# One transformer block: four token mixers, gated FFN, gated embedding, final norm

A Trainium2 kernel in Tile, and a series of changes to it. Each change is traced through the code, then its result is given.

`run` walks a list of `steps`: `load_slab` brings a weight slab into a `raw` slot, up to two slabs ahead, and splits it into a high and a low F32R part, and `body` multiplies it with split activations on the Tensor engine. Sums collect in the six `mm` banks, with `start` only on the first product of each bank, and an `evac` function reads each bank on the Scalar and Vector engines. Smaller work such as convolutions, pooling and norm statistics is queued by `defer` and `fill` and emitted by `pump` between slabs. Temporaries come from rings of fixed size (`short`, `duo`, `long_duo`, `wide`), in which a tile takes a slot at its first write and returns it after its last access. The framework derives every semaphore from the order in which the code reads and writes tiles.

## The inputs

The reference program's inputs, by name, type and shape:

~~~text
x: float32 [1, 256, 2048]
p: float32 [1, 1, 256, 256]
norm_mix_g: float32 [1, 2048]
w_in: float32 [1, 2048, 4096]
sgu_ln_g: float32 [1, 4, 128]
sgu_ln_b: float32 [1, 4, 128]
sgu_w: float32 [1, 4, 128, 128]
sgu_b: float32 [1, 4, 128]
sc_conv_w: float32 [1, 3, 512]
cf_conv_w: float32 [1, 31, 512]
cf_conv_b: float32 [1, 512]
cf_ln_g: float32 [1, 512]
cf_ln_b: float32 [1, 512]
pool_w: float32 [1, 4, 128, 128]
pool_scale: float32 [1, 512]
w_out: float32 [1, 2048, 2048]
norm_ffn_g: float32 [1, 2048]
w_gate: float32 [1, 2048, 5632]
w_up: float32 [1, 2048, 5632]
w_down: float32 [1, 5632, 2048]
norm_ple_g: float32 [1, 2048]
w_ple_gate: float32 [1, 2048, 2048]
w_ple_proj: float32 [1, 256, 2048]
final_norm_g: float32 [2048]
~~~

## The kernel

This version passes the check below.

~~~python
from collections import deque
from contextlib import ExitStack
import concourse.bass as bass
import concourse.tile as tile
from concourse import mybir
from concourse.masks import make_identity
from concourse._compat import with_exitstack
F32 = mybir.dt.float32
F32R = mybir.dt.float32r
I32 = mybir.dt.int32
AF = mybir.ActivationFunctionType
ALU = mybir.AluOpType
P = 128
T = 256
TT = T // P
D = 2048
KD = D // P
GW = 512
HEADS = 4
CONF = 31
PLE = 256
EPS = 1e-6
POOLS = (2, 4, 8, 16)
PADC = CONF - 1
PADP = 16
FFN_CUTS = (3, 3, 3, 2)
AHEAD = 2
X_SQUARES = 3
CONV_DVE = 8
BUDGET = 2.8
BUDGET_OUT = 2.8
OVERDRAFT = 2.0
WARM = 9
_SECTIONS = (
    ("g_mix", 16), ("g_ffn", 16), ("g_ple", 16), ("g_fin", 16),
    ("cf_b", 4), ("cf_g", 4), ("cf_lb", 4), ("pool_s", 4), ("sgu_g", 4),
    ("sc_w", 12), ("cf_w", 4 * CONF),
)
_AT, _n = {}, 0
for _name, _w in _SECTIONS:
    _AT[_name] = _n
    _n += _w
NPAR = _n
@with_exitstack
def trunk(ctx: ExitStack, tc: tile.TileContext, xT, pT, par, w_in, sgu_wT, sgu_lb, sgu_b,
          pool_w, w_out, w_gate, w_up, w_down, w_pg, w_pp, g_last, outT, out_last):
    nc = tc.nc
    PS = bass.MemoryType.PSUM
    const = ctx.enter_context(tc.tile_pool(name="const", bufs=1))
    hp_ = ctx.enter_context(tc.tile_pool(name="resid", bufs=1))
    asp = ctx.enter_context(tc.tile_pool(name="asp", bufs=28))
    rawp = ctx.enter_context(tc.tile_pool(name="rawp", bufs=3))
    wsp = ctx.enter_context(tc.tile_pool(name="wsp", bufs=3))
    work = ctx.enter_context(tc.tile_pool(name="work", bufs=1))
    mm = ctx.enter_context(tc.tile_pool(name="mm", bufs=6, space=PS))
    aux = ctx.enter_context(tc.tile_pool(name="aux", bufs=2, space=PS))
    def act(out, in_, func=AF.Copy, bias=0.0, scale=1.0):
        nc.scalar.activation(out, in_, func, bias=bias, scale=scale)
    def tt(out, a, b, op):
        nc.vector.tensor_tensor(out=out, in0=a, in1=b, op=op)
    def ts(out, a, s1, op0, s2=None, op1=ALU.bypass):
        nc.vector.tensor_scalar(out=out, in0=a, scalar1=s1, scalar2=s2, op0=op0, op1=op1)
    def stt(out, a, s, b, op0, op1):
        nc.vector.scalar_tensor_tensor(out=out, in0=a, scalar=s, in1=b, op0=op0, op1=op1)
    def short():
        return work.tile([P, T], F32, tag="short", name="short", bufs=9)
    def duo(pad=PADP):
        return work.tile([P, 2, PADP + T], F32, tag="duo", name="duo", bufs=5)[:, :, PADP - pad:]
    def long_duo(pad=0):
        t = work.tile([P, 2, PADC + T], F32, tag="long_duo", name="long_duo", bufs=6)
        return t[:, :, PADC - pad:]
    def both(row):
        return row.rearrange("p (a t) -> p a t", a=1).broadcast_to([P, 2, T])
    def wide():
        return work.tile([P, 512], F32, tag="wide", name="wide", bufs=4)
    def bank():
        return mm.tile([P, 512], F32, tag="mm", name="ps_mm")
    def wk(tag, n=T, bufs=2):
        return work.tile([P, n], F32, tag=tag, name=tag, bufs=bufs)
    def split(src, scale=None):
        a = asp.tile([P, 2, T], F32R, tag="a", name="a")
        hi = a[:, 0, :]
        if scale is None:
            act(hi, src)
            tt(a[:, 1, :], src, hi.bitcast(F32), ALU.subtract)
        else:
            act(hi, src, scale=scale)
            stt(a[:, 1, :], src, scale, hi.bitcast(F32), ALU.mult, ALU.subtract)
        return a
    def rsqrt(v, n, tag, a=None):
        y = wk(tag + "y", n)
        q = wk(tag + "q", n)
        if a is None:
            a = wk(tag + "a", n)
            ts(y.bitcast(I32), v.bitcast(I32), -0.5, ALU.mult, float(0x5F3759DF), ALU.add)
            ts(a, v, -0.5, ALU.mult)
        else:
            ts(y.bitcast(I32), a.bitcast(I32), -0.5, ALU.mult,
               float(0x5F3759DF - 2 ** 30 - 2 ** 22), ALU.add)
        for _ in range(3):
            if n > TT:
                tt(q, y, y, ALU.mult)
                tt(q, q, a, ALU.mult)
            else:
                for i in range(n):
                    c = slice(i, i + 1)
                    stt(q[:, c], y[:, c], a[:, c], y[:, c], ALU.mult, ALU.mult)
            stt(y, q, 1.5, y, ALU.add, ALU.mult)
        return y
    prm = const.tile([P, NPAR], F32, name="prm")
    g_mix = const.tile([P, KD], F32, name="g_mix")
    h4 = [hp_.tile([P, 4, T], F32, name=f"h{i}") for i in range(KD // 4)]
    h = [h4[k // 4][:, k % 4, :] for k in range(KD)]
    x_in = xT.rearrange("(k p) t -> p k t", p=P)
    def col(name, j):
        if name == "g_mix":
            return g_mix[:, j:j + 1]
        return prm[:, _AT[name] + j:_AT[name] + j + 1]
    nc.scalar.dma_start(out=g_mix, in_=par[:, _AT["g_mix"]:_AT["g_mix"] + KD])
    for k in range(2):
        nc.scalar.dma_start(out=h4[0][:, k:k + 1, :], in_=x_in[:, k:k + 1, :])
    ones = const.tile([P, P], F32, name="ones")
    nc.vector.memset(ones, 1.0)
    mean_of = const.tile([P, P], F32, name="mean_of")
    nc.gpsimd.memset(mean_of, 1.0 / GW)
    act(const.tile([P, 1], F32, name="warm"), ones[:, 0:1], AF.Sigmoid)
    ps_warm = aux.tile([P, 512], F32, tag="aux", name="ps_warm")
    for _ in range(WARM):
        nc.tensor.matmul(ps_warm[:, :P], ones, ones, start=True, stop=True)
    ident = const.tile([P, P], F32, name="ident")
    make_identity(nc, ident)
    ones_r = const.tile([P, P], F32R, name="ones_r")
    act(ones_r, ones)
    pp = [None] * KD
    def bcast_rows(col_tile, n=TT):
        dg = work.tile([P, 2, T], F32R, tag="dg", name="dg", bufs=1)
        for t in range(n):
            hi, lo = dg[:, 0, t * P:(t + 1) * P], dg[:, 1, t * P:(t + 1) * P]
            act(hi, ident, scale=col_tile[:, t:t + 1])
            stt(lo, ident, col_tile[:, t:t + 1], hi.bitcast(F32), ALU.mult, ALU.subtract)
        def rows():
            ps = aux.tile([P, 512], F32, tag="aux", name="ps_bc")[:, :n * P]
            nc.tensor.matmul(ps, ones_r, dg[:, 0, :n * P], start=True, stop=False)
            nc.tensor.matmul(ps, ones_r, dg[:, 1, :n * P], start=False, stop=True)
            return ps
        return rows
    def token_sums(x):
        ps = aux.tile([P, 512], F32, tag="aux", name="ps_sum")
        for t in range(TT):
            nc.tensor.matmul(ps[:, t:t + 1], x[:, t * P:(t + 1) * P], ones[:, 0:1],
                             start=True, stop=True)
        return ps[:, :TT]
    def rms(acc):
        v = wk("rv", TT)
        ts(v, token_sums(acc), 1.0 / D, ALU.mult, EPS, ALU.add)
        r_tok = rsqrt(v, TT, "rs")
        rows = bcast_rows(r_tok)
        def second():
            r = wk("r")
            act(r, rows())
            return r
        return r_tok, second
    def square(j, acc):
        if j == 0:
            act(acc, h[0], AF.Square)
        else:
            sq = short()
            act(sq, h[j], AF.Square)
            tt(acc, acc, sq, ALU.add)
    steps = []
    now, credit = [0], [0]
    bg, fill = [], deque()
    def load_slab(i, w, k0, nk, cols, hold=False):
        n = sum(c for _, c in cols)
        raw = rawp.tile([P, 4, 512], F32, tag="raw", name="raw")
        def load(s, e):
            src = w[(k0 + s) * P:(k0 + e) * P, :]
            if len(cols) == 1:
                c0 = cols[0][0]
                nc.sync.dma_start(
                    out=raw[:, s:e, :n],
                    in_=src.rearrange("(k p) n -> p k n", p=P)[:, :, c0:c0 + n])
            else:
                (c0, cn), b = cols[0], cols[0][0] // GW
                for k in range(s, e):
                    nc.sync.dma_start(
                        out=raw[:, k, :n].rearrange("p (b c) -> p b c", b=2),
                        in_=src[(k - s) * P:(k - s + 1) * P, :].rearrange("p (b c) -> p b c", c=GW)[
                            :, b:b + 2, c0 % GW:c0 % GW + cn])
        def load_x(s, e):
            nc.sync.dma_start(out=h4[i][:, s:e, :], in_=x_in[:, 4 * i + s:4 * i + e, :])
        if hold:
            load(0, nk)
            parts = []
            for s in range(nk):
                hi = asp.tile([P, 2, T], F32R, tag="a", name="hold_hi").rearrange("p a t -> p (a t)")
                lo = asp.tile([P, 2, T], F32R, tag="a", name="hold_lo").rearrange("p a t -> p (a t)")
                act(hi, raw[:, s, :])
                tt(lo, raw[:, s, :], hi.bitcast(F32), ALU.subtract)
                parts.append((hi, lo))
            return parts
        step = 1 if i == 0 else 2 if i < KD // 4 else nk
        for s in range(0, nk, step):
            load(s, s + step)
            if 4 * i + s > 1 and i < KD // 4:
                load_x(s, s + step)
        if i == 1:
            nc.sync.dma_start(out=prm, in_=par)
        hi = wsp.tile([P, 4, 512], F32R, tag="whi", name="whi")
        lo = wsp.tile([P, 4, 512], F32R, tag="wlo", name="wlo")
        some = 1 if i == 0 else 2 if i < KD // 4 else 4
        for s in range(0, nk, some):
            e = min(s + some, nk)
            act(hi[:, s:e, :n], raw[:, s:e, :n])
            if i < KD // 4:
                for k in range(4 * i + s, 4 * i + e):
                    xs.append(split(h[k], col("g_mix", k)))
            tt(lo[:, s:e, :n], raw[:, s:e, :n], hi[:, s:e, :n].bitcast(F32), ALU.subtract)
        parts = [(hi[:, j, :], lo[:, j, :]) for j in range(nk)]
        if X_SQUARES <= i < X_SQUARES + KD // 4:
            x = h4[i - X_SQUARES]
            for q in range(2):
                sq = sums1 if i == X_SQUARES and q == 0 else duo(0)
                act(sq, x[:, 2 * q:2 * q + 2, :], AF.Square)
                if sq is not sums1:
                    tt(sums1, sums1, sq, ALU.add)
            if i == X_SQUARES + 3:
                tt(acc1, sums1[:, 0, :], sums1[:, 1, :], ALU.add)
        return parts
    def defer(cost, fn, wait=0):
        bg.append((now[0] + wait, cost, fn))
    def pump(n):
        credit[0] += n
        while credit[0] > -OVERDRAFT:
            i = next((i for i, x in enumerate(bg) if x[0] <= now[0]), None)
            if i is not None:
                _, cost, fn = bg.pop(i)
            elif fill and credit[0] > 0:
                cost, fn = fill.popleft()
            else:
                credit[0] = min(credit[0], 0.0)
                return
            fn()
            credit[0] -= cost
    def spend(cost):
        credit[0] -= cost
    def flush():
        while bg or fill:
            now[0] += 0 if any(x[0] <= now[0] for x in bg) else 1
            pump(1e9)
        credit[0] = 0
    def group(w, cols, k0s, acts, evac, budget=0.0, hooks=None, wide_out=False, ms=None,
              halves=False):
        n = sum(c for _, c in cols) // P
        ps, begun = [], set()
        def body(i, k0, nk, parts):
            last = i == len(k0s) - 1
            if i == 0:
                ps.extend(bank() for _ in range(n if wide_out else n // 2))
            tiles = acts(i)
            def product(m, j, low, first=False, final=False):
                c, a = slice(m * P, (m + 1) * P), tiles[j]
                w = parts[j][low][:, c]
                if wide_out:
                    o, r = ((ps[m][:, T:], a[:, 0, :]) if low
                            else (ps[m], a.rearrange("p a t -> p (a t)")))
                    nc.tensor.matmul(o, w, r, start=first, stop=final)
                    return
                o = ps[m // 2][:, m % 2 * T:(m % 2 + 1) * T]
                nc.tensor.matmul(o, w, a[:, 0, :], start=first, stop=final and low == 1)
                if not low:
                    nc.tensor.matmul(o, w, a[:, 1, :], start=False, stop=final)
            order = list(ms or range(n))
            by_k = [(m, j) for j in range(nk) for m in order]
            by_m = [(m, j) for m in order for j in range(nk)]
            if halves and i == 0 and not last:
                todo = [(m, j, low) for ms_ in (order[:2], order[2:]) for low in (0, 1)
                        for j in range(nk) for m in ms_]
            elif not last:
                todo = [(m, j, low) for low in ((0, 1), (1, 0))[i % 2] for m, j in by_k]
            else:
                head = [(m, 0, 0) for m in order] if i == 0 else []
                todo = head + [(m, j, 1) for m, j in by_k]
                todo += [(m, j, 0) for m, j in by_m if (m, j, 0) not in head]
            for m, j, low in todo:
                b = m if wide_out else m // 2
                st = b not in begun
                begun.add(b)
                done = last and j == nk - 1 and not low
                product(m, j, low, st, done and (wide_out or m % 2 == 1))
                if done and wide_out:
                    evac(m, ps[m])
                elif done and m % 2:
                    evac(m // 2, ps[m // 2].rearrange("p (a t) -> p a t", a=2))
            for f in (hooks or {}).get(i, ()):
                f()
        for i, (k0, nk) in enumerate(k0s):
            steps.append(((w, k0, nk, cols), lambda p, i=i, k0=k0, nk=nk: body(i, k0, nk, p), budget))
    def paired(evac):
        held = {}
        def f(m, ps):
            p = m // 2
            if p not in held:
                held[p] = duo(0)
            z = held[p][:, m % 2, :]
            act(z, ps[:, T:])
            tt(z, ps[:, :T], z, ALU.add)
            spend(0.45)
            if m % 2:
                evac(p, held[p])
        return f
    def token_products(ps, t, tiles, parts, start, stop, x=slice(0, 512)):
        c = slice(t * P, (t + 1) * P)
        for j, (a, (whi, wlo)) in enumerate(zip(tiles, parts)):
            nc.tensor.matmul(ps, a[:, 0, c], whi[:, x], start=start and j == 0, stop=False)
            nc.tensor.matmul(ps, a[:, 0, c], wlo[:, x], start=False, stop=False)
            nc.tensor.matmul(ps, a[:, 1, c], whi[:, x], start=False,
                             stop=stop and j == len(tiles) - 1)
    def run():
        ready = deque()
        for i, (_, body, budget) in enumerate(steps):
            while len(ready) <= AHEAD and i + len(ready) < len(steps):
                slab = steps[i + len(ready)][0]
                ready.append(load_slab(i + len(ready), *slab) if slab else None)
            now[0] = i
            body(ready.popleft())
            pump(budget)
    xs = []
    acc1, sums1 = wk("acc", bufs=2), duo(0)
    full = [(i, 4) for i in range(0, KD, 4)]
    r1 = r1sq = r_tok1 = None
    small = {}
    def load_small():
        wm = const.tile([P, HEADS, P], F32, name="wmT")
        nc.sync.dma_start(out=wm, in_=sgu_wT.rearrange("h s t -> s h t"))
        lnb = wide().rearrange("p (h d) -> p h d", h=HEADS)
        nc.sync.dma_start(
            out=lnb, in_=sgu_lb.rearrange("(o h) d -> o h d", o=1).broadcast_to([P, HEADS, P]))
        bsb = const.tile([P, HEADS, P], F32, name="bsb")
        nc.sync.dma_start(
            out=bsb, in_=sgu_b.rearrange("(o h) d -> o h d", o=1).broadcast_to([P, HEADS, P]))
        plw = const.tile([P, HEADS, P], F32, name="plw")
        nc.sync.dma_start(out=plw, in_=pool_w.rearrange("g c d -> c g d"))
        nc.gpsimd.affine_select(out=wm, in_=wm, compare_op=ALU.is_ge, fill=0.0, base=0,
                                pattern=[[0, HEADS], [1, P]], channel_multiplier=-1)
        act(wm, wm, scale=0.5)
        rec = const.tile([P, PADP], F32, name="rec")
        nc.gpsimd.iota(rec, pattern=[[1, PADP]], base=1, channel_multiplier=0,
                       allow_small_or_imprecise_dtypes=True)
        nc.vector.reciprocal(out=rec, in_=rec)
        small.update(wm=wm, bsb=bsb, plw=plw, rec=rec)
        def bias():
            ps = aux.tile([P, 512], F32, tag="aux", name="ps_b").rearrange("p (h t) -> p h t", h=HEADS)
            for hd in range(HEADS):
                nc.tensor.matmul(ps[:, hd, :], lnb[:, hd, :], wm[:, hd, :], start=True, stop=True)
            stt(bsb, bsb, 0.5, ps, ALU.mult, ALU.add)
        defer(0.6, bias, 3)
    mix = [None] * KD
    sig_c, hc, cv2 = {}, {}, {}
    def evac_c(q):
        def f(p, ps):
            spend(0.9)
            z = duo(0)
            tt(z, ps, both(r1), ALU.mult)
            if p == 1:
                act(z, z, AF.Sigmoid)
                sig_c[q] = z
                return
            hc[q] = long_duo(PADC)
            nc.gpsimd.memset(hc[q][:, :, :PADC], 0.0)
            tt(hc[q][:, :, PADC:], z, sig_c[q], ALU.mult)
            fill.append((0.0, lambda: conv0(q)))
            for k in range(1, CONF):
                fill.append((0.6 if k % CONV_DVE else 0.8, lambda k=k: conv(q, k)))
        return f
    def conv0(q):
        cv2[q] = work.tile([P, 2, T], F32, tag="cv", name="cv", bufs=2)
        for a in range(2):
            i = 2 * q + a
            act(cv2[q][:, a, :], hc[q][:, a, :T], AF.Identity, bias=col("cf_b", i), scale=col("cf_w", i))
    def conv(q, k):
        by_act = k % CONV_DVE
        prod = duo(0) if by_act else None
        for a in range(2):
            i = 2 * q + a
            x, w = hc[q][:, a, k:k + T], col("cf_w", k * 4 + i)
            if by_act:
                act(prod[:, a, :], x, scale=w)
            else:
                stt(cv2[q][:, a, :], x, w, cv2[q][:, a, :], ALU.mult, ALU.add)
        if by_act:
            tt(cv2[q], cv2[q], prod, ALU.add)
        if k == CONF - 1 and q == 1:
            defer(0.6, c_mean, 1)
    def total(s, a, b):
        tt(s, a, b, ALU.add)
        tt(s[:, 0, :], s[:, 0, :], s[:, 1, :], ALU.add)
        return s[:, 0, :]
    def c_mean():
        t = total(duo(0), cv2[0], cv2[1])
        def rows():
            ps = aux.tile([P, 512], F32, tag="aux", name="ps_mean")[:, :T]
            nc.tensor.matmul(ps, mean_of, t, start=True, stop=True)
            return ps
        defer(1.4, lambda: c_centre(rows), 1)
    def c_centre(rows):
        mean = both(rows())
        sqs = []
        for q in range(2):
            tt(cv2[q], cv2[q], mean, ALU.subtract)
            sqs.append(duo(0))
            act(sqs[q], cv2[q], AF.Square)
        defer(1.5, lambda: c_var(sqs), 1)
    def c_var(sqs):
        v = wk("cvv", TT)
        ts(v, token_sums(total(sqs[0], *sqs)), 1.0 / GW, ALU.mult, EPS, ALU.add)
        rows = bcast_rows(rsqrt(v, TT, "rs"))
        defer(4.0, lambda: c_out(rows), 1)
    def c_out(rows):
        r = both(rows())
        for q in range(2):
            tt(cv2[q], cv2[q], r, ALU.mult)
            y, sg = duo(0), duo(0)
            for a in range(2):
                i = 2 * q + a
                act(y[:, a, :], cv2[q][:, a, :], AF.Identity, bias=col("cf_lb", i),
                    scale=col("cf_g", i))
            act(sg, y, AF.Sigmoid)
            tt(y, y, sg, ALU.mult)
            for a in range(2):
                mix[8 + 2 * q + a] = split(y[:, a, :])
    def gelu2(z, s, g):
        act(s, z, AF.Square)
        act(s, s, AF.Identity, bias=1.0, scale=0.044715)
        tt(s, s, z, ALU.mult)
        act(s, s, AF.Tanh, scale=0.7978845608028654)
        stt(g, s, 1.0, z, ALU.add, ALU.mult)
    xn = {}
    ps_v = []
    def group_v():
        def body(k0, parts):
            if k0 == 0:
                ps_v.extend(bank() for _ in range(TT))
            for j in range(4):
                for t in range(TT):
                    token_products(ps_v[t], t, xs[k0 + j:k0 + j + 1], parts[j:j + 1], k0 + j == 0,
                                   k0 + j == KD - 1)
        for k0 in range(0, KD, 4):
            steps.append(((w_in, k0, 4, [(GW, GW)]), lambda p, k0=k0: body(k0, p), 0.0))
    def evac_v():
        for t in range(TT):
            z = wide()
            act(z, ps_v[t], scale=r_tok1[:, t:t + 1])
            xn[t] = wide()
            gelu2(z, wide(), xn[t])
            defer(1.7, lambda t=t: v_stats(t), 1)
    def v_stats(t):
        st = wk("vst", HEADS * 6).rearrange("p (a s) -> p a s", s=6)
        mv = wk("vmv", HEADS * 2).rearrange("p (a s) -> p a s", s=2)
        for hd in range(HEADS):
            nc.vector.bn_stats(out=st[:, hd, :], in_=xn[t][:, hd * P:(hd + 1) * P])
        for hd in range(HEADS):
            nc.vector.bn_aggr(out=mv[:, hd, :], in_=st[:, hd, :])
        v = wk("vvar", HEADS)
        ts(v, mv[:, :, 1], 4 * EPS, ALU.add)
        rs = rsqrt(v, HEADS, "vr")
        nm = wk("vnm", HEADS)
        stt(nm, mv[:, :, 0], -1.0, rs, ALU.mult, ALU.mult)
        for hd in range(HEADS):
            c = slice(hd * P, (hd + 1) * P)
            act(xn[t][:, c], xn[t][:, c], AF.Identity, bias=nm[:, hd:hd + 1],
                scale=rs[:, hd:hd + 1])
    def evac_u(p, ps):
        spend(2.0)
        z, u = duo(0), long_duo()
        tt(z, ps, both(r1), ALU.mult)
        gelu2(z, duo(0), u)
        defer(2.0, lambda: sgu(p, u), 1)
    def sgu(p, u):
        sp = aux.tile([P, 512], F32, tag="aux", name="ps_sp").rearrange(
            "p (m a t) -> p m a t", m=2, a=TT)
        o = duo(0)
        for a in range(2):
            m = 2 * p + a
            for t in range(TT):
                nc.tensor.matmul(sp[:, a, t, :], xn[t][:, m * P:(m + 1) * P], small["wm"][:, m, :],
                                 start=True, stop=True)
        for a in range(2):
            m = 2 * p + a
            b3 = small["bsb"][:, m:m + 1, :].broadcast_to([P, TT, P])
            stt(o[:, a, :].rearrange("p (a t) -> p a t", a=TT), sp[:, a], col("sgu_g", m), b3,
                ALU.mult, ALU.add)
        tt(o, o, u, ALU.mult)
        for a in range(2):
            mix[2 * p + a] = split(o[:, a, :])
    hb, cb = {}, {}
    def evac_bh(p, ps):
        spend(0.6)
        hb[p] = long_duo()
        tt(hb[p], ps, both(r1sq), ALU.mult)
    def evac_bc(p, ps):
        spend(0.6)
        q = duo(2)
        nc.gpsimd.memset(q[:, :, :2], 0.0)
        tt(q[:, :, 2:], ps, hb[p], ALU.mult)
        def finish():
            cb[p] = long_duo()
            for a in range(2):
                c = cb[p][:, a, :]
                act(c, q[:, a, :T], scale=col("sc_w", 2 * p + a))
                for k in (1, 2):
                    stt(c, q[:, a, k:k + T], col("sc_w", 4 * k + 2 * p + a), c, ALU.mult, ALU.add)
            tt(cb[p], cb[p], both(r1), ALU.mult)
        defer(2.2, finish)
    def evac_bb(p, ps):
        spend(1.3)
        if p not in cb:
            flush()
        o = duo(0)
        tt(o, ps, cb[p], ALU.mult)
        for a in range(2):
            mix[4 + 2 * p + a] = split(o[:, a, :])
    def evac_d(p, ps):
        spend(0.6)
        z = duo()
        nc.gpsimd.memset(z[:, :, :PADP], 0.0)
        tt(z[:, :, PADP:], ps, both(r1), ALU.mult)
        defer(2.0 + p, lambda: pool(p, z))
    def pool(p, z):
        out = duo(0)
        for a in range(2):
            w, d, s = POOLS[2 * p + a], 1, z[:, a, :]
            sums = [duo()[:, 0, :], duo()[:, 0, :]] if w > 2 else []
            while d < w:
                last = 2 * d == w
                n = out[:, a, :] if last else sums[0]
                lo = PADP if last else 2 * d
                tt(n if last else n[:, lo:], s[:, lo:], s[:, lo - d:PADP + T - d], ALU.add)
                s, d = n, 2 * d
                sums.reverse()
            s = out[:, a, :]
            stt(s[:, :w], s[:, :w], float(w), small["rec"][:, :w], ALU.mult, ALU.mult)
            stt(s, s, 1.0 / w, z[:, a, PADP:], ALU.mult, ALU.subtract)
        def project():
            po = aux.tile([P, 512], F32, tag="aux", name="ps_po")
            for a in range(2):
                nc.tensor.matmul(po[:, a * T:(a + 1) * T], small["plw"][:, 2 * p + a, :],
                                 out[:, a, :], start=True, stop=True)
            for a in range(2):
                m = 2 * p + a
                mix[12 + m] = split(po[:, a * T:(a + 1) * T], col("pool_s", m))
        defer(0.8, project, 1)
    CA, CG = 5 * GW, 6 * GW
    x4 = lambda i: xs[4 * i:4 * i + 4]
    first = {}
    def stats_first():
        nonlocal r_tok1
        r_tok1, first["second"] = rms(acc1)
    def rest_first():
        nonlocal r1, r1sq
        r1 = const.tile([P, T], F32, name="r1")
        act(r1, first["second"]())
        r1sq = const.tile([P, T], F32, name="r1sq")
        act(r1sq, r1, AF.Square)
        evac_v()
        load_small()
    def project(cols, evac, **kw):
        group(w_in, cols, full, x4, paired(evac), BUDGET, wide_out=True, halves=True, **kw)
    group_v()
    project([(CA, 256), (CG, 256)], evac_c(0), ms=(2, 3, 0, 1),
            hooks={1: [stats_first], 2: [rest_first]})
    project([(CA + 256, 256), (CG + 256, 256)], evac_c(1), ms=(2, 3, 0, 1))
    project([(0, GW)], evac_u)
    project([(7 * GW, GW)], evac_d)
    project([(2 * GW, GW)], evac_bh)
    project([(4 * GW, GW)], evac_bc)
    project([(3 * GW, GW)], evac_bb)
    stats = {}
    def stats_hooks(acc, key):
        def one():
            stats[key] = rms(acc)
        def two():
            stats[key] = stats[key][0], stats[key][1]()
        return one, two
    def add_residual(j, ps):
        tt(h[j], ps[:, :T], h[j], ALU.add)
        tt(h[j], ps[:, T:], h[j], ALU.add)
    hs = [None] * KD
    acc2 = wk("acc", bufs=2)
    def out_group(g, order):
        last = order[-1] == 2
        def ev(m, ps):
            spend(0.9)
            add_residual(4 * g + m, ps)
        def ev_last(p, ps):
            spend(2.4)
            o = h4[g][:, 2 * p:2 * p + 2, :]
            tt(o, ps, o, ALU.add)
            for j in (4 * g + 2 * p, 4 * g + 2 * p + 1):
                hs[j] = split(h[j], col("g_ffn", j))
                square(j, acc2)
        def tiles(i):
            k = 4 * order[i]
            if any(t is None for t in mix[k:k + 4]):
                flush()
            return mix[k:k + 4]
        group(w_out, [(g * GW, GW)], [(4 * k, 4) for k in order], tiles, ev_last if last else ev,
              BUDGET_OUT, wide_out=not last, halves=not last)
    for k_order in ((0, 3, 1), (2,)):
        for g in range(4):
            out_group(g, k_order)
    hs2 = [None] * KD
    acc3 = wk("acc", bufs=2)
    def ffn(g0, ng, final):
        acts = []
        gs = {}
        def ev_gate(m, ps):
            l = short()
            act(l, ps[:, T:])
            z = short()
            tt(z, ps[:, :T], l, ALU.add)
            tt(z, z, stats["ffn"][1], ALU.mult)
            s = short()
            act(s, z, AF.Sigmoid)
            tt(s, s, stats["ffn"][1], ALU.mult)
            gs[m] = short()
            tt(gs[m], z, s, ALU.mult)
        def ev_up(m, ps):
            l = short()
            act(l, ps[:, T:])
            o = short()
            tt(o, ps[:, :T], l, ALU.add)
            tt(o, o, gs[m], ALU.mult)
            acts.append(split(o))
        h4s = lambda i: hs[4 * i:4 * i + 4]
        for g in range(g0, g0 + ng):
            group(w_gate, [(g * GW, GW)], full, h4s, ev_gate, wide_out=True,
                  hooks={i + 1: [f] for i, f in enumerate(stats_hooks(acc2, "ffn"))}
                  if g == 0 else None)
            group(w_up, [(g * GW, GW)], full, h4s, ev_up, wide_out=True)
        for g in range(4):
            def ev(m, ps, g=g):
                j = 4 * g + m
                add_residual(j, ps)
                if final:
                    hs2[j] = split(h[j], col("g_ple", j))
                    square(j, acc3)
            group(w_down, [(g * GW, GW)], [(4 * g0 + k, 4) for k in range(0, 4 * ng, 4)],
                  lambda i: acts[4 * i:4 * i + 4], ev, wide_out=True,
                  hooks={0: [(lambda: load_p()) if g == 2 else (lambda: p_tiles(0))]}
                  if final and g > 1 else None)
    g0 = 0
    for ng in FFN_CUTS:
        ffn(g0, ng, g0 + ng == sum(FFN_CUTS))
        g0 += ng
    psp = []
    def p_tiles(i):
        if not psp:
            for k in range(PLE // P):
                psp.append(split(pk[0][:, k, :]))
        return psp
    def evac_p(g):
        def f(p, ps):
            pp2 = long_duo()
            act(pp2, ps)
            pp[4 * g + 2 * p:4 * g + 2 * p + 2] = [pp2[:, a, :] for a in range(2)]
        return f
    pp_last = [None] * TT
    def p_last(parts):
        a = p_tiles(0)
        for t in range(TT):
            ps = bank()
            token_products(ps, t, a, parts, True, True)
            pp_last[t] = wide()
            act(pp_last[t], ps)
    pk = []
    def load_p():
        pk.append(duo(0))
        nc.sync.dma_start(out=pk[0], in_=pT.rearrange("(k p) t -> p k t", p=P))
    ple_stats = stats_hooks(acc3, "ple")
    for g in range(3):
        group(w_pp, [(g * GW, GW)], [(0, 2)], p_tiles, evac_p(g),
              hooks={0: [ple_stats[0]]} if g == 2 else None)
    steps.append(((w_pp, 0, 2, [(3 * GW, GW)]), p_last, 0.0))
    acc4 = wk("acc", bufs=2)
    h_last, base, g_row = [None] * TT, [], []
    def load_g():
        t = asp.tile([P, 2, T], F32R, tag="a", name="g_row").bitcast(F32)
        g_row.append(t.rearrange("p a t -> p (a t)"))
        nc.sync.dma_start(out=g_row[0], in_=g_last.broadcast_to([P, GW]))
    def turn(t):
        ps = aux.tile([P, 512], F32, tag="aux", name="ps_turn")
        for m in range(4):
            nc.tensor.transpose(ps[:, m * P:(m + 1) * P], h[12 + m][:, t * P:(t + 1) * P], ident)
        h_last[t] = wide()
        act(h_last[t], ps)
    def base_sums():
        base.append(wk("base", TT, bufs=1))
        ts(base[0], token_sums(acc4), 1.0 / D, ALU.mult, EPS, ALU.add)
    waiting = []
    def gated():
        if waiting:
            j, z = waiting.pop()
            tt(z, z, pp[j], ALU.mult)
            tt(h[j], h[j], z, ALU.add)
            square(j, acc4)
            act(h[j], h[j], scale=col("g_fin", j))
    for g in range(3):
        def ev(m, ps, g=g):
            z, l = short(), short()
            act(l, ps[:, T:])
            tt(z, ps[:, :T], l, ALU.add)
            tt(z, z, stats["ple"][1], ALU.mult)
            act(z, z, AF.Sigmoid)
            gated()
            waiting.append((4 * g + m, z))
            if m == 3:
                gated()
        hooks = {0: [ple_stats[1], load_g], 1: [lambda: turn(0)], 2: [lambda: turn(1)]}
        group(w_pg, [(g * GW, GW)], full, lambda i: hs2[4 * i:4 * i + 4], ev, wide_out=True,
              hooks=hooks if g == 0 else None)
    held, out_rest = [], []
    outT3 = outT.rearrange("(k p) t -> p k t", p=P)
    z_last, zg_last, part = [None] * TT, [None] * TT, [None] * TT
    def gate_last(t, q, ps):
        if q == 0:
            z_last[t] = asp.tile([P, 2, T], F32R, tag="a", name="z_last").bitcast(F32)
            zg_last[t] = wide()
            part[t] = wk("part", 2)
        z, x = z_last[t][:, q, :], slice(q * T, (q + 1) * T)
        act(z, ps, AF.Sigmoid, scale=stats["ple"][0][:, t:t + 1])
        tt(z, z, pp_last[t][:, x], ALU.mult)
        tt(z, z, h_last[t][:, x], ALU.add)
        nc.scalar.activation(short(), z, AF.Square, scale=D ** -0.5,
                             accum_out=part[t][:, q:q + 1])
        tt(zg_last[t][:, x], z, g_row[0][:, x], ALU.mult)
        if q == 0:
            ts(part[t][:, 0:1], part[t][:, 0:1], base[0][:, t:t + 1], ALU.add, -0.5, ALU.mult)
    def finish(t):
        c = slice(t * P, (t + 1) * P)
        a = wk("rv", TT)[:, :1]
        stt(a, part[t][:, 1:2], -0.5, part[t][:, 0:1], ALU.mult, ALU.add)
        r = rsqrt(None, 1, "rs", a)
        dg = wk("dg_last", P, bufs=1)
        ts(dg, ident, r, ALU.mult)
        for q in range(2):
            x = slice(q * T, (q + 1) * T)
            act(zg_last[t][:, x], zg_last[t][:, x], scale=r)
            nc.sync.dma_start(out=out_last[c, x], in_=zg_last[t][:, x])
        def rest():
            ps_r = aux.tile([P, 512], F32, tag="aux", name="ps_bc")[:, :P]
            nc.tensor.matmul(ps_r, ones, dg, start=True, stop=True)
            for i, (k, n) in enumerate(((0, 2), (2, 2), (4, 4), (8, 2), (10, 2))):
                o = h4[k // 4][:, k % 4:k % 4 + n, c]
                tt(o, o, ps_r.rearrange("p (a t) -> p a t", a=1).broadcast_to([P, n, P]), ALU.mult)
                (nc.scalar, nc.sync)[i % 2].dma_start(out=outT3[:, k:k + n, c], in_=o)
        return rest
    ps_a = []
    def last_a(i):
        def body(parts):
            held.append(parts)
            if i == 0:
                ps_a.append(bank())
            token_products(ps_a[0], 0, hs2[4 * i:4 * i + 4], parts, i == 0, i == 3)
            if i == 3:
                base_sums()
                for q in range(2):
                    gate_last(0, q, ps_a[0][:, q * T:(q + 1) * T])
                out_rest.append(finish(0))
        return body
    def last_b(q):
        def body(parts):
            ps = bank()[:, :T]
            for i in range(4):
                token_products(ps, 1, hs2[4 * i:4 * i + 4], held[i], i == 0, i == 3,
                               slice(q * T, (q + 1) * T))
            gate_last(1, q, ps)
            if q:
                out_rest.append(finish(1))
            out_rest[-1]()
        return body
    for i in range(4):
        steps.append(((w_pg, 4 * i, 4, [(3 * GW, GW)], i < 1), last_a(i), 0.0))
    for q in range(2):
        steps.append((None, last_b(q), 0.0))
    run()
def kernel(x, p, norm_mix_g, w_in, sgu_ln_g, sgu_ln_b, sgu_w, sgu_b, sc_conv_w,
           cf_conv_w, cf_conv_b, cf_ln_g, cf_ln_b, pool_w, pool_scale, w_out,
           norm_ffn_g, w_gate, w_up, w_down, norm_ple_g, w_ple_gate, w_ple_proj,
           final_norm_g):
    import numpy as np
    import concourse.bacc as bacc
    from concourse.bass_utils import run_bass_kernel_spmd
    def c(a):
        return np.ascontiguousarray(np.asarray(a))
    def channels(a):
        return np.asarray(a).reshape(-1, P).T
    small = {
        "g_mix": norm_mix_g, "g_ffn": norm_ffn_g, "g_ple": norm_ple_g, "g_fin": final_norm_g,
        "cf_b": cf_conv_b, "cf_g": cf_ln_g, "cf_lb": cf_ln_b, "pool_s": pool_scale,
        "sgu_g": sgu_ln_g, "sc_w": sc_conv_w, "cf_w": cf_conv_w,
    }
    par = np.concatenate([channels(small[n]) for n, _ in _SECTIONS], axis=1)
    arrays = {
        "xT": c(np.asarray(x)[0].T), "pT": c(np.asarray(p)[0, 0].T), "par": c(par),
        "w_in": c(w_in)[0], "sgu_wT": c(np.asarray(sgu_w)[0].transpose(0, 2, 1)),
        "sgu_lb": c(sgu_ln_b)[0], "sgu_b": c(sgu_b)[0], "pool_w": c(pool_w)[0],
        "w_out": c(w_out)[0], "w_gate": c(w_gate)[0], "w_up": c(w_up)[0],
        "w_down": c(w_down)[0], "w_pg": c(w_ple_gate)[0], "w_pp": c(w_ple_proj)[0],
        "g_last": c(final_norm_g)[None, D - GW:],
    }
    nc = bacc.Bacc("TRN2", target_bir_lowering=False, num_devices=1)
    args = [nc.dram_tensor(n, a.shape, mybir.dt.from_np(a.dtype), kind="ExternalInput").ap()
            for n, a in arrays.items()]
    args.append(nc.dram_tensor("outT", (D - GW, T), F32, kind="ExternalOutput").ap())
    args.append(nc.dram_tensor("out_last", (T, GW), F32, kind="ExternalOutput").ap())
    with tile.TileContext(nc) as tc:
        trunk(tc, *args)
    r = run_bass_kernel_spmd(nc, [arrays], core_ids=[0])
    out = r.results[0]
    return np.concatenate([out["outT"].T, out["out_last"]], axis=1)[None]
~~~

## The check

Each version is built for the chip and then run in the instruction-level simulator with its race detector on. The run must end, and the outputs must be finite and agree with the reference within bounds. A version can fail by a data race (a PSUM bank conflict among them), a semaphore race, a deadlock, NaN or inf, wrong values, a read of memory that it has not written, or a refusal by the build. The simulator fills memory that was never written with NaN and refuses most reads of bytes that still belong to an earlier tile. Tile gives a tile its slot at its first write; tiles of one tag take their slots in the order in which the code first writes them, while other ready work may be reordered; a deadlock over slots is found when the kernel is built.

## Change 1, to the kernel above

~~~diff
--- before.py
+++ after.py
@@ -63,7 +63,7 @@
     def stt(out, a, s, b, op0, op1):
         nc.vector.scalar_tensor_tensor(out=out, in0=a, scalar=s, in1=b, op0=op0, op1=op1)
     def short():
-        return work.tile([P, T], F32, tag="short", name="short", bufs=9)
+        return work.tile([P, T], F32, tag="short", name="short", bufs=4)
     def duo(pad=PADP):
         return work.tile([P, 2, PADP + T], F32, tag="duo", name="duo", bufs=5)[:, :, PADP - pad:]
     def long_duo(pad=0):
@@ -132,6 +132,14 @@
     ones_r = const.tile([P, P], F32R, name="ones_r")
     act(ones_r, ones)
     pp = [None] * KD
+    tst = wide()
+    nc.vector.memset(tst, 1.0)
+    tsr = wide().bitcast(F32R)
+    act(tsr, tst)
+    tsr2 = wide()
+    nc.vector.transpose(out=tsr2, in_=tsr.bitcast(F32))
+    tst2 = wide().bitcast(F32R).rearrange("p (a b) -> p a b", a=2)
+    act(tst2[32:64, :, 32:64], tsr2[64:96, 0:256].rearrange("p (a b) -> p a b", a=2)[:, :, 0:32])
     def bcast_rows(col_tile, n=TT):
         dg = work.tile([P, 2, T], F32R, tag="dg", name="dg", bufs=1)
         for t in range(n):
~~~

The change cuts the `short` ring from nine slots to four and adds a start-up sequence on `wide` tiles that transposes an F32 view of `tsr`. Two things are to be checked: whether the F32 `transpose` into `tsr2` is legal and writes every byte the last `act` reads, and whether four `short` slots cover `gs[0]` to `gs[3]` plus the temporaries of `ev_gate` and `ev_up`.

`nc.vector.memset(tst, 1.0)` fills [128, 512], `act(tsr, tst)` writes the same area, and the transpose reads `tsr.bitcast(F32)` and writes F32 `tsr2` in 4 by 16 blocks of 32 by 32. The last `act` reads partitions 64 to 95, columns 0 to 31 and 128 to 159, all of them written. This place holds.

`ev_gate(m)` first writes `l`, `z`, `s` and `gs[m]`, in that order. `l` is free once `tt(z, ps[:, :T], l, ALU.add)` has read it, `z` and `s` only after `tt(gs[m], z, s, ALU.mult)`, and `gs[m]` after `tt(o, o, gs[m], ALU.mult)` in `ev_up(m)`. After m = 0 and 1, `gs[0]` and `gs[1]` hold two slots.

At m = 2, `l` returns its slot, `z` and `s` hold the other two, and `gs[2]` needs a fifth. The write of `gs[2]` is what would release `z` and `s`. Releasing `gs[0]` needs `ev_up(0)`, whose `l` and `o` are `short` tiles that follow `gs[2]` in the tag's order. The circle is closed, and no slot returns.

Verdict: it deadlocks.

Result: the version deadlocked.

~~~text
DeadlockException: Deadlock detected!
Tile short_3171 (needed by I-3172, InstTensorTensor from kernel.py::60) is waiting for a slot of tag 'short' (without tag= or offset=, a tile's tag is its name) of pool 'work' (bufs=4); all of that tag's slots are held by short_3143, short_3157, short_3165, short_3168.
Tile ps_mm_3382 (needed by I-3386, InstMatmult from kernel.py::275) is waiting for a slot of tag 'mm' of pool 'mm' (bufs=6); all of that tag's slots are held by ps_mm_2971, ps_mm_3193, ps_mm_3194, ps_mm_3195, ps_mm_3196, ps_mm_3381.
Tile whi_3419 (needed by I-3421, InstActivation from kernel.py::58) is waiting for a slot of tag 'whi' (without tag= or offset=, a tile's tag is its name) of pool 'wsp' (bufs=3); all of that tag's slots are held by whi_3269, whi_3307, whi_3377.
[cut]
~~~

## Change 2, to the kernel above

~~~diff
--- before.py
+++ after.py
@@ -30,7 +30,7 @@
 BUDGET = 2.8
 BUDGET_OUT = 2.8
 OVERDRAFT = 2.0
-WARM = 9
+WARM = 8
 _SECTIONS = (
     ("g_mix", 16), ("g_ffn", 16), ("g_ple", 16), ("g_fin", 16),
     ("cf_b", 4), ("cf_g", 4), ("cf_lb", 4), ("pool_s", 4), ("sgu_g", 4),
@@ -116,9 +116,9 @@
         if name == "g_mix":
             return g_mix[:, j:j + 1]
         return prm[:, _AT[name] + j:_AT[name] + j + 1]
+    nc.scalar.dma_start(out=h4[0][:, 0:1, :], in_=x_in[:, 0:1, :])
     nc.scalar.dma_start(out=g_mix, in_=par[:, _AT["g_mix"]:_AT["g_mix"] + KD])
-    for k in range(2):
-        nc.scalar.dma_start(out=h4[0][:, k:k + 1, :], in_=x_in[:, k:k + 1, :])
+    nc.scalar.dma_start(out=h4[0][:, 1:4, :], in_=x_in[:, 1:4, :])
     ones = const.tile([P, P], F32, name="ones")
     nc.vector.memset(ones, 1.0)
     mean_of = const.tile([P, P], F32, name="mean_of")
@@ -202,7 +202,7 @@
         step = 1 if i == 0 else 2 if i < KD // 4 else nk
         for s in range(0, nk, step):
             load(s, s + step)
-            if 4 * i + s > 1 and i < KD // 4:
+            if 0 < i < KD // 4:
                 load_x(s, s + step)
         if i == 1:
             nc.sync.dma_start(out=prm, in_=par)
@@ -211,10 +211,10 @@
         some = 1 if i == 0 else 2 if i < KD // 4 else 4
         for s in range(0, nk, some):
             e = min(s + some, nk)
-            act(hi[:, s:e, :n], raw[:, s:e, :n])
             if i < KD // 4:
                 for k in range(4 * i + s, 4 * i + e):
                     xs.append(split(h[k], col("g_mix", k)))
+            act(hi[:, s:e, :n], raw[:, s:e, :n])
             tt(lo[:, s:e, :n], raw[:, s:e, :n], hi[:, s:e, :n].bitcast(F32), ALU.subtract)
         parts = [(hi[:, j, :], lo[:, j, :]) for j in range(nk)]
         if X_SQUARES <= i < X_SQUARES + KD // 4:
@@ -605,7 +605,7 @@
                 flush()
             return mix[k:k + 4]
         group(w_out, [(g * GW, GW)], [(4 * k, 4) for k in order], tiles, ev_last if last else ev,
-              BUDGET_OUT, wide_out=not last, halves=not last)
+              BUDGET_OUT, wide_out=not last)
     for k_order in ((0, 3, 1), (2,)):
         for g in range(4):
             out_group(g, k_order)
@@ -716,9 +716,16 @@
             waiting.append((4 * g + m, z))
             if m == 3:
                 gated()
+        def ev2(p, ps, g=g):
+            z = duo(0)
+            tt(z, ps, both(stats["ple"][1]), ALU.mult)
+            act(z, z, AF.Sigmoid)
+            for a in range(2):
+                waiting.append((4 * g + 2 * p + a, z[:, a, :]))
+                gated()
         hooks = {0: [ple_stats[1], load_g], 1: [lambda: turn(0)], 2: [lambda: turn(1)]}
-        group(w_pg, [(g * GW, GW)], full, lambda i: hs2[4 * i:4 * i + 4], ev, wide_out=True,
-              hooks=hooks if g == 0 else None)
+        group(w_pg, [(g * GW, GW)], full, lambda i: hs2[4 * i:4 * i + 4], (ev, ev, ev2)[g],
+              wide_out=g < 2, hooks=hooks if g == 0 else None)
     held, out_rest = [], []
     outT3 = outT.rearrange("(k p) t -> p k t", p=P)
     z_last, zg_last, part = [None] * TT, [None] * TT, [None] * TT
~~~

The change reorders the first loads and splits, drops one warm-up matmul and the `halves` order in `out_group`, and evacuates the third `w_pg` group in pairs through `ev2`. Two things are to be checked: whether every slice of `h4` is loaded before `split` reads it, and whether `ev2` receives complete sums and passes each column through `gated` before `base_sums` reads `acc4`.

The scalar queue loads column 0 and then columns 1 to 3 of `h4[0]`; for i = 1, 2, 3, `load_x(0, 2)` and `load_x(2, 4)` run under `if 0 < i < KD // 4:`. That is 4 + 12 = 16 columns, each written once by a line that stands before the `split(h[k], col("g_mix", k))` reading it, so a semaphore holds each `split` back. Moving `split` ahead of the write of `hi` swaps writers of different tiles.

With `wide_out` false a bank holds two m of 256 columns each, and only its first product has `start`. The Trainium skill's "PSUM — Partial Sum Buffer" says this clears the bits of the whole bank, so the second m's first product overwrites and later ones add. In the last slab the `low` = 1 products come first, and `evac` follows the odd m, when both sums are complete.

`ev` leaves `waiting` empty at m = 3, and `ev2` appends and pops columns 8 to 11 one by one. Twelve columns reach `square(j, acc4)` before `last_a(3)` calls `base_sums`.

Verdict: it passes the check.

Result: the version passed the check.

## Change 3, to the kernel above

~~~diff
--- before.py
+++ after.py
@@ -63,7 +63,7 @@
     def stt(out, a, s, b, op0, op1):
         nc.vector.scalar_tensor_tensor(out=out, in0=a, scalar=s, in1=b, op0=op0, op1=op1)
     def short():
-        return work.tile([P, T], F32, tag="short", name="short", bufs=9)
+        return work.tile([P, T], F32, tag="short", name="short", bufs=4)
     def duo(pad=PADP):
         return work.tile([P, 2, PADP + T], F32, tag="duo", name="duo", bufs=5)[:, :, PADP - pad:]
     def long_duo(pad=0):
@@ -132,6 +132,15 @@
     ones_r = const.tile([P, P], F32R, name="ones_r")
     act(ones_r, ones)
     pp = [None] * KD
+    tst = const.tile([P, 256], F32, name="tst")
+    tst2 = const.tile([P, 2, P], F32R, name="tst2")
+    nc.vector.memset(tst, 1.0)
+    tsr = const.tile([P, 256], F32R, name="tsr")
+    act(tsr, tst)
+    tsr2 = const.tile([P, 256], F32R, name="tsr2")
+    nc.vector.transpose(out=tsr2, in_=tsr)
+    act(tst2[32:64, :, 32:64], tsr2[64:96, :].rearrange("p (a b) -> p a b", a=2)[:, :, 0:32])
+    nc.vector.transpose(out=tst, in_=tst)
     def bcast_rows(col_tile, n=TT):
         dg = work.tile([P, 2, T], F32R, tag="dg", name="dg", bufs=1)
         for t in range(n):
~~~

The change cuts the `short` ring from nine slots to four and adds four `const` tiles with an F32R transpose, a cross-partition copy and an in-place transpose. Two things are to be checked: whether four `short` slots cover `gs[0]` to `gs[3]` plus the temporaries of `ev_gate` and `ev_up`, and whether `nc.vector.transpose` may take F32R for `tsr` and `tsr2`.

`gs[0]` to `gs[3]` come from `short()`, as do `l`, `z` and `s` of `ev_gate`. `gs[m]` is last read by `tt(o, o, gs[m], ALU.mult)` in `ev_up(m)`. For m = 0 and 1 four slots suffice, since `z` and `s` return after `tt(gs[m], z, s, ALU.mult)`; `gs[0]` and `gs[1]` keep two. For m = 2, `l` and `z` take the others, `l` returns its slot after the `tt` into `z`, and `s` takes it: 2 + 2 = 4 held. `gs[2]` waits for a slot, `z` and `s` wait for the write of `gs[2]`, and `gs[0]` and `gs[1]` wait for `ev_up`, whose `l` and `o` follow `gs[2]` in the tag's order. The circle is closed.

`tsr` and `tsr2` are F32R operands of `nc.vector.transpose`, which the encoding check of that instruction does not admit: a second fault. It is met later, because slots are given out when `with tile.TileContext(nc) as tc:` closes and encoding follows. Space is no obstacle: `const` gains 4 KiB and `short` loses 5.

Verdict: it deadlocks.

Result: the version deadlocked.

~~~text
DeadlockException: Deadlock detected!
Tile short_3172 (needed by I-3173, InstTensorTensor from kernel.py::60) is waiting for a slot of tag 'short' (without tag= or offset=, a tile's tag is its name) of pool 'work' (bufs=4); all of that tag's slots are held by short_3144, short_3158, short_3166, short_3169.
Tile ps_mm_3383 (needed by I-3387, InstMatmult from kernel.py::276) is waiting for a slot of tag 'mm' of pool 'mm' (bufs=6); all of that tag's slots are held by ps_mm_2972, ps_mm_3194, ps_mm_3195, ps_mm_3196, ps_mm_3197, ps_mm_3382.
Tile whi_3420 (needed by I-3422, InstActivation from kernel.py::58) is waiting for a slot of tag 'whi' (without tag= or offset=, a tile's tag is its name) of pool 'wsp' (bufs=3); all of that tag's slots are held by whi_3270, whi_3308, whi_3378.
[cut]
~~~
